# A change to a kernel

A Trainium2 kernel in raw Bass. Each change is traced through the code before it is run; then its result is given, and at the end why.

## The inputs

From the reference program:

~~~python
D_MODEL = 1024
BATCH = 1
SEQ = 256
DEPTH = 2
DEC_BATCH = 8
DEC_SEQ = 8
PAST_LEN = 2048
PAGE_SIZE = 128
MIX_WIDTH = D_MODEL
SGU_HEADS = 4
SGU_WIDTH = MIX_WIDTH // 2
SGU_HEAD_DIM = SGU_WIDTH // SGU_HEADS
CHUNK = 128
POOL_WINDOWS = (2, 4, 8, 16)
POOL_GROUPS = len(POOL_WINDOWS)
POOL_WIDTH = MIX_WIDTH - SGU_WIDTH
POOL_GROUP_DIM = POOL_WIDTH // POOL_GROUPS
POOL_BUF = max(POOL_WINDOWS) - 1
IN_WIDTH = 2 * SGU_WIDTH + POOL_WIDTH
D_FF = 7 * D_MODEL // 2
N_EXPERTS = 8
TOP_K = 2
N_DENSE = (DEPTH + 1) // 2
N_MOE = DEPTH // 2
EPS = 1e-6
kernel_name = 'hybrid_sgu_pool_adaln_decoder_step'
_drawn_inputs = setup_inputs
def setup_inputs(seed: int = 0) -> dict:
    key = jax.random.key(seed)
    ks = jax.random.split(key, 32)
    f32 = jnp.float32
    nrm = lambda k, shape, s: jax.random.normal(k, shape, f32) * s
    gain = lambda k, shape: 1.0 + nrm(k, shape, 0.02)
    return {
        'x_prompt': nrm(ks[0], (BATCH, SEQ, D_MODEL), 1.0),
        'x_sample': nrm(ks[1], (DEC_BATCH, DEC_SEQ, D_MODEL), 1.0),
        'state_pool': nrm(ks[2], (DEPTH, DEC_BATCH, POOL_BUF, POOL_WIDTH), 1.0),
        'c_prompt': nrm(ks[3], (BATCH, D_MODEL), 1.0),
        'c_sample': nrm(ks[4], (DEC_BATCH, D_MODEL), 1.0),
        'norm1_g': gain(ks[5], (DEPTH, D_MODEL)),
        'norm2_g': gain(ks[6], (DEPTH, D_MODEL)),
        'ada_w': nrm(ks[7], (DEPTH, D_MODEL, 6 * D_MODEL), 0.5 * D_MODEL ** -0.5),
        'ada_b': nrm(ks[8], (DEPTH, 6 * D_MODEL), 0.02),
        'w_in': nrm(ks[9], (DEPTH, D_MODEL, IN_WIDTH), D_MODEL ** -0.5),
        'v_norm_g': gain(ks[10], (DEPTH, SGU_WIDTH)),
        'v_norm_b': nrm(ks[11], (DEPTH, SGU_WIDTH), 0.02),
        'sgu_w': nrm(ks[12], (DEPTH, SGU_HEADS, CHUNK, CHUNK), CHUNK ** -0.5),
        'sgu_b': 1.0 + nrm(ks[13], (DEPTH, SGU_HEADS, CHUNK), 0.1),
        'pool_w': nrm(ks[14], (DEPTH, POOL_GROUPS, POOL_GROUP_DIM, POOL_GROUP_DIM), POOL_GROUP_DIM ** -0.5),
        'pool_scale': 1.0 + nrm(ks[15], (DEPTH, POOL_WIDTH), 0.1),
        'branch_a_g': gain(ks[16], (DEPTH, SGU_WIDTH)),
        'branch_b_g': gain(ks[17], (DEPTH, POOL_WIDTH)),
        'w_out': nrm(ks[18], (DEPTH, MIX_WIDTH, D_MODEL), MIX_WIDTH ** -0.5),
        'ffn_w1': nrm(ks[19], (N_DENSE, D_MODEL, D_FF), D_MODEL ** -0.5),
        'ffn_w3': nrm(ks[20], (N_DENSE, D_MODEL, D_FF), D_MODEL ** -0.5),
        'ffn_w2': nrm(ks[21], (N_DENSE, D_FF, D_MODEL), D_FF ** -0.5),
        'router_w': nrm(ks[22], (N_MOE, D_MODEL, N_EXPERTS), D_MODEL ** -0.5),
        'moe_w1': nrm(ks[23], (N_MOE, N_EXPERTS, D_MODEL, D_FF), D_MODEL ** -0.5),
        'moe_w3': nrm(ks[24], (N_MOE, N_EXPERTS, D_MODEL, D_FF), D_MODEL ** -0.5),
        'moe_w2': nrm(ks[25], (N_MOE, N_EXPERTS, D_FF, D_MODEL), D_FF ** -0.5),
        'final_g': gain(ks[26], (D_MODEL,)),
    }
def setup_inputs(seed=0):
    import zlib
    import numpy as np
    out = dict(_drawn_inputs(seed))
    spreads = {}
    factors = {'norm2_g': 3.449,
     'v_norm_g': 2.907,
     'v_norm_b': 2.82,
     'branch_a_g': 6.145,
     'branch_b_g': 6.316,
     'final_g': 2.777}
    for name, (base, spread) in spreads.items():
        noise = np.random.default_rng([zlib.crc32(name.encode()), seed]).standard_normal(out[name].shape)
        drawn = base * np.exp(spread * noise) if base else spread * noise
        out[name] = __import__('jax').numpy.asarray(drawn.astype(out[name].dtype))
    for name, factor in factors.items():
        out[name] = (out[name] * factor).astype(out[name].dtype)
    return out
~~~

## The kernel

This version passes the check below. Parts that the changes do not touch are left out, as marked.

~~~python
from contextlib import ExitStack
import numpy as np
import concourse.bass as bass
import concourse.mybir as mybir
F32 = mybir.dt.float32
F32R = mybir.dt.float32r
I32 = mybir.dt.int32
U32 = mybir.dt.uint32
ALU = mybir.AluOpType
ACT = mybir.ActivationFunctionType
AX = mybir.AxisListType
P = 128
D = 1024
KD = D // P
DEPTH = 2
NP_TOK = 256
NSEQ = 8
TS = 8
NS_TOK = NSEQ * TS
T = NP_TOK + NS_TOK
VBLK = (0, P, T - P)
BLK = [P, P, NS_TOK]
NBLK = len(BLK)
ROWS = 1 + NSEQ
NMOD = 6 * KD
# ... lines 26 to 28 left out
BUF = 15
# ... lines 30 to 32 left out
B = 512
KB = B // P
# ... lines 35 to 40 left out
SPL = 3
# ... lines 42 to 47 left out
GROUPS = [(0, 0, 4), (0, 0, 4), (0, 1, 8), (0, 2, 8), (1, 0, 8), (1, 1, 8), (1, 2, 8)]
GROUP_AT = [sum(n for _, _, n in GROUPS[:g]) for g in range(len(GROUPS) + 1)]
FIRST_A, FIRST_B = 0, 1
SELF_A, SELF_B = [2, 5], [3, 6]
# ... lines 52 to 65 left out
START, START_S = {}, {}
# ... lines 67 to 69 left out
        for _ in range(part[1]):
# ... lines 71 to 75 left out
        for _ in range(part[2]):
# ... lines 77 to 81 left out
S_IN = [START_S["in", l] for l in range(DEPTH)]
S_OUT = [START_S["out", l] for l in range(DEPTH)]
S_FFN = START_S["ffn", 0]
# ... lines 85 to 106 left out
def write_program(nc, ctx, d, o):
# ... lines 108 to 116 left out
    w_hi = sb("w_hi", [P, SPL, KB, B], F32R)
    w_lo = sb("w_lo", [P, SPL, KB, B], F32R)
# ... lines 119 to 135 left out
    (h_hi, h_lo, g_hi, g_lo), (xs_hi, xs_lo, gt_hi, gt_lo, gt2_hi, gt2_lo, slot_sel, scale_row, shift_row) = views(
        "split", F32R,
        [(KD, T), (KD, T), (KB, T), (KB, T)],
        [(KD, P), (KD, P), (KB, P), (KB, P), (KB, P), (KB, P), (D,), (D,), (D,)])
# ... lines 140 to 143 left out
    hf = sb("hf", [P, KD, T])
# ... lines 145 to 148 left out
    mod = sb("mod", [P, DEPTH, NMOD, ROWS])
    gain = sb("gain", [P, DEPTH, 2, KD, ROWS])
# ... lines 151 to 153 left out
    ones = sb("ones", [P, P])
# ... lines 155 to 240 left out
    ps = ctx.enter_context(nc.psum_tensor("ps", [P, 8, 512], F32))
    raw_in = [sem(f"raw_in{i}") for i in range(RAW)]
    hi_ready = sem("hi_ready")
    lo_ready = sem("lo_ready")
    split_used = sem("split_used")
    plain_used = sem("plain_used")
# ... lines 247 to 250 left out
    buf_in = sem("buf_in")
# ... lines 252 to 258 left out
    pool_step = sem("pool_step")
    dve = sem("dve")
    act_c = sem("act_c")
    prep_tr = sem("prep_tr")
    prep_cp = sem("prep_cp")
# ... lines 264 to 269 left out
    row_sq = sem("row_sq")
# ... lines 271 to 275 left out
    affine = sem("affine")
    hhi = sem("hhi")
    h_ready = sem("h_ready")
# ... lines 279 to 378 left out
    def _(sp):
        def load(u, src, dst=None):
            if u >= RAW:
                plain, n = KIND[u - RAW]
                sp.wait_ge(plain_used if plain else lo_ready, n + 1)
            sp.dma_start(raw[:, u % RAW] if dst is None else dst, src).then_inc(raw_in[u % RAW], 16)
        def load_ada(g, i0, i1):
            l, part, _ = GROUPS[g]
# ... lines 387 to 419 left out
        def load_next_mixer():
# ... lines 421 to 423 left out
            load_ada(SELF_A[1], 6, 8)
# ... lines 425 to 442 left out
        sp.wait_ge(plain_used, GROUP_AT[NEXT + 1])
        with sp.Fori(1, NSTEP) as s:
            for j, src in enumerate(dyn_units(*w, s)):
                sp.wait_ge(lo_ready, s * 6 + (S_FFN + 4 - 6 + j - RAW + 1))
# ... lines 447 to 456 left out
        for j, (wide, narrow) in enumerate(((scale_row, scale_s), (shift_row, shift_s), (gt2p, gt2s[0:NS_TOK]))):
            by_row = d['mod_rows'][j].rearrange("(k r) c -> r k c", r=ROWS)
            sp.dma_start(wide.rearrange("p (k c) -> p k c", c=P), by_row[0].partition_broadcast(P)).then_inc(rows_in, 16)
            for b in range(NSEQ):
                sp.dma_start(narrow[b * TS:(b + 1) * TS].rearrange("p (k c) -> p k c", c=P),
                             by_row[1 + b].partition_broadcast(TS)).then_inc(rows_in, 16)
        def load_item(i, e):
            w = (d['moe_w1'][0, e], d['moe_w3'][0, e], d['moe_w2'][0, e])
            def put(j, src, s=None):
                n = i * N_FFN + (S_MOE + j - RAW + 1)
                sp.wait_ge(lo_ready, n if s is None else n + s * 6)
# ... lines 468 to 476 left out
        sp.wait_ge(plain_used, n_plain)
# ... lines 478 to 495 left out
    def _(gp):
# ... lines 497 to 501 left out
        def load_layer(l):
            gp.dma_start(pw[:], d['pool_w'][l].rearrange("g c e -> c g e")).then_inc(layer_in, 16)
            gp.dma_start(g_bias[:].rearrange("p h t -> p (h t)"),
                         d['sgu_b'][l].rearrange("h t -> (h t)").partition_broadcast(P)).then_inc(layer_in, 16)
            gp.dma_start(vng[:], d['v_norm_g'][l].partition_broadcast(P)).then_inc(layer_in, 16)
            gp.dma_start(vnb[:], d['v_norm_b'][l].partition_broadcast(P)).then_inc(layer_in, 16)
# ... lines 508 to 512 left out
        g.memset(ones[:], 1.0)
        step(g.memset(eps[:], EPS))
        g.nop().then_inc(const, 1)
        g.affine_select(out=below[:], in_=ones[:], compare_op=ALU.is_gt, fill=0.0, base=0,
# ... lines 517 to 520 left out
        step(g.tensor_copy(pidx[:], idx_now[:].bitcast(I32)))
        g.memset(pp[:, :, 0:PADP], 0.0)
        g.memset(tok_ss[:], 1.0)
        g.memset(tok_sd[:], 1.0)
        g.memset(upto[:], 0.0)
        g.memset(run0[:], 0.0)
        g.memset(run1[:], 0.0)
# ... lines 528 to 541 stand in the diff
            ssrc = sp_[:, l]
            for j, w in enumerate(WIN):
                sdst, half = (wsb if j % 2 else wsa), w // 2
                ins = g.tensor_tensor(sdst[:, j:, :, w - 1:], ssrc[:, j:, :, w - 1:],
                                      ssrc[:, j:, :, w - 1 - half:BUF + TS - half], ALU.add)
                if j < 3:
                    step(ins)
                ssrc = sdst
            ins.then_inc(win_s, 1)
            if l == 0:
                for j in range(DEPTH):
                    gp.dma_start(o[3][j, :, 0:BUF - TS, :], d['state_pool'][j, :, TS:BUF, :]).then_inc(stored, 16)
                gp.wait_ge(prep_cp, 5)
# ... lines 555 to 562 left out
            gp.dma_start(o[2][l, 0], pst[NS_TOK:NS_TOK + BUF]).then_inc(stored, 16)
            gp.dma_start(o[3][l, :, BUF - TS:, :], pst[0:NS_TOK]).then_inc(stored, 16)
            if l + 1 < DEPTH:
                gp.wait_ge(ya_done, l + 1)
                gp.wait_ge(pool_mm, H * (l + 1))
                load_layer(l + 1)
# ... lines 569 to 573 left out
        for k in range(0, KD, 2):
            gp.wait_ge(x_new, 2 * KD // 2 + k // 2 + 1)
            g.tensor_tensor(xs_scaled[:, k:k + 2, :].rearrange("p k (b t) -> p k b t", t=TS),
                            x[:, k:k + 2, NP_TOK:T].rearrange("p k (b t) -> p k b t", t=TS),
                            gain[:, 1, 1, k:k + 2, 1:ROWS].unsqueeze(3).to_broadcast([P, 2, NSEQ, TS]),
# ... lines 579 to 630 left out
        gp.wait_ge(lo_ready, n_items * N_FFN + (S_MOE - 4))
# ... lines 632 to 636 left out
    def _(act):
        a = nc.scalar
        cur = [0]
        def hi(s, n=None):
            u = U_OF_SPLIT[s]
            act.wait_ge(raw_in[u % RAW], 16 * (u // RAW + 1))
            if s >= SPL:
                act.wait_ge(split_used, s - SPL + 1)
            a.activation(w_hi[:, s % SPL], raw[:, u % RAW], ACT.Copy).then_inc(hi_ready, 1)
        def hi_loop(u0, s0, j, t, per):
            act.wait_ge(raw_in[(u0 + j) % RAW], t * 16 + 16 * ((u0 + j) // RAW + 1))
            act.wait_ge(split_used, per + (s0 + j - SPL + 1))
            a.activation(w_hi[:, (s0 + j) % SPL], raw[:, (u0 + j) % RAW], ACT.Copy).then_inc(hi_ready, 1)
# ... lines 650 to 661 left out
        def ada_rows(g):
            act.wait_ge(plain_used, GROUP_AT[g + 1])
# ... lines 664 to 666 left out
        def std(n, bank, width):
            act.wait_ge(ssum, n + 1)
            a.activation(stdt[:], ps[:, bank, 0:T], ACT.Sqrt, scale=1.0 / width, bias=eps[:]).then_inc(std_ready, 1)
        def first_std():
            act.wait_ge(x_in, 16 * N_X)
            for b in range(NBLK):
                n = BLK[b]
                if b:
                    act.wait_ge(row_sq, b)
                a.activation(x_sq[0:n, 0:D], xtok[0:n, b, :], ACT.Square,
                             accum_out=v_mv[0:n, b, 0:1]).then_inc(row_sq, 1)
            act.wait_ge(row_sq, NBLK)
            act.wait_ge(zeroed, 1)
            a.activation(v_std[:, 0:2], v_mv[:, 0:2, 0], ACT.Sqrt, scale=1.0 / D, bias=eps[:])
            a.activation(v_std[0:NS_TOK, 2:3], v_mv[0:NS_TOK, 2, 0:1], ACT.Sqrt, scale=1.0 / D,
                         bias=eps[0:NS_TOK]).then_inc(std_ready, 1)
        def norm_std(l, which):
            n = 2 * l + which
            for k in range(0, KD, 2):
                if n == 1 and k == 0:
                    hi_to(S_FFN + 2)
                if n == 2 and k == 0:
                    a.activation(etop[:, 0:1], eps[:], ACT.Sqrt)
                    hi_to(S_IN[1] + 1)
                act.wait_ge(x_new, 4 * (n - 1) + k // 2 + 1)
                a.activation(sq[:, k:k + 2, :], x[:, k:k + 2, :], ACT.Square).then_inc(sq_ready, 1)
            std(4 * l + 3 * which, 0, D)
        def norm_affine(l, which):
            n = 2 * l + which
            for b in range(KD // 2):
                act.wait_ge(scaled, 4 * n + b + 1)
                for k in (2 * b, 2 * b + 1):
# ... lines 699 to 713 stand in the diff
                act.wait_ge(mixed, n_mix + k // 2 + 1)
                a.activation(h_hi[:, k0 + k:k0 + k + 2, 0:T], hf[:, k0 + k:k0 + k + 2, :], ACT.Copy).then_inc(mixed_hi, 1)
        def yb_copy(l, gi):
            act.wait_ge(pool_mm, H * l + gi + 1)
            a.activation(yb[:, gi, :], ps[:, POOL_BANK[gi], 0:T], ACT.Copy,
                         scale=vec[:, l, R_PS + gi:R_PS + gi + 1]).then_inc(yb_done, 1)
        def p_copies(l, used):
            act.wait_ge(split_used, used)
            a.activation(pp[:, :, PADP:], ps[:, 0:H, 0:NP_TOK], ACT.Copy).then_inc(p_out, 1)
            for gi in range(H):
                a.activation(sp_[:, l, gi, :, BUF:], ps[:, gi, NP_TOK:T].rearrange("p (b t) -> p b t", t=TS),
                             ACT.Copy)
            a.activation(sps[:, :, 0:NS_TOK], ps[:, 0:H, NP_TOK:T], ACT.Copy)
            a.activation(sps[:, :, NS_TOK:], ps[:, 0:H, NP_TOK - BUF:NP_TOK], ACT.Copy).then_inc(p_out, 1)
# ... lines 728 to 733 left out
        def pool_norm(l):
# ... lines 735 to 738 left out
            a.activation(v_std[:], v_mv[:, :, 1], ACT.Sqrt, bias=eps[:]).then_inc(v_sd, 1)
# ... lines 740 to 744 left out
        def project_in_first():
            s = S_IN[0]
# ... lines 747 to 749 left out
            act.wait_ge(split_used, s + 4)
# ... lines 751 to 755 left out
            ada_rows(SELF_A[0])
            act.wait_ge(prep_tr, 13)
            pool_norm(0)
        def project_in_next():
            s = S_IN[1]
            hi_to(s + 2)
            ada_rows(SELF_A[1])
# ... lines 763 to 768 left out
            act.wait_ge(split_used, s + 4)
            act.wait_ge(h_ready, 12)
# ... lines 771 to 775 left out
        def mixer(l):
            act.wait_ge(split_used, S_IN[l] + N_IN)
# ... lines 778 to 793 left out
            hi_to(S_OUT[l] + N_OUT)
            if l == 0:
                hi_to(S_FFN + 1)
        def norm(l, which):
            norm_std(l, which)
            norm_affine(l, which)
# ... lines 800 to 811 stand in the diff
        def ffn_silu(used):
            act.wait_ge(split_used, used)
            a.activation(silu_t[:], ps[:, 0:KB, 0:T], ACT.Silu).then_inc(f_silu, 1)
        def ffn_hi(used, mul, out=g_hi):
            act.wait_ge(split_used, used)
            act.wait_ge(f_mul, mul)
# ... lines 818 to 840 left out
        ffn_hi(s1 + 34, 7, h_hi)
# ... lines 842 to 855 left out
        a.activation(tok_sb[:], tok_ss[:, 0, :], ACT.Identity, scale=1.0 / D, bias=eps[:]).then_inc(tok_sq, 1)
        for b in range(NBLK):
            tok_square(b, 1)
        for b in range(NBLK):
            n = BLK[b]
            act.wait_ge(tok_sq, NBLK + 2 + b)
            a.activation(tok_sd[0:n, b:b + 1], tok_ss[0:n, 1, b:b + 1], ACT.Sqrt, scale=1.0 / D,
                         bias=tok_sb[0:n, b:b + 1]).then_inc(tok_std, 1)
# ... lines 864 to 867 left out
        for half in range(2):
            cols = slice(half * HALF, (half + 1) * HALF)
            for b in range(NBLK):
                n = BLK[b]
                act.wait_ge(xg_done, half * NBLK + b + 1)
                a.activation(htok[0:n, b, cols], htok[0:n, b, cols], ACT.Copy,
                             scale=tok_rs[0:n, b:b + 1]).then_inc(xg_scaled, 1)
# ... lines 875 to 889 left out
        def e_item(i, last):
            def e_up(j, s=None):
                k = i * N_FFN if s is None else i * N_FFN + s * 6
                turn = i * (N_FFN // RAW) if s is None else i * (N_FFN // RAW) + s
                hi_loop(U_MOE, S_MOE, j, turn, k)
            def e_silu_step(s):
                act.wait_ge(split_used, i * N_FFN + (S_MOE + 2) if s is None else i * N_FFN + s * 6 + (S_MOE - 2 + 2))
                act.wait_ge(e_mu, i * NSTEP + 1 if s is None else i * NSTEP + s + 1)
# ... lines 898 to 913 left out
            act.wait_ge(split_used, i * N_FFN + (S_MOE + N_FFN - 4))
            if last:
                gt_split(i * NSTEP + NSTEP, gt2_hi)
                e_up(N_FFN - 1)
                for c in range(2):
                    act.wait_ge(split_used, i * N_FFN + (S_MOE + N_FFN - 1 + c))
# ... lines 920 to 926 left out
            act.wait_ge(split_used, i * N_FFN + (S_MOE + N_FFN - 1))
            act.wait_ge(y_free, i + 1)
            a.activation(e_y[:, 0:B], ps[:, 3, :], ACT.Copy)
            act.wait_ge(split_used, i * N_FFN + (S_MOE + N_FFN))
# ... lines 931 to 939 left out
        def y_norm(b):
# ... lines 941 to 944 left out
            a.activation(y_sd[0:n, b:b + 1], y_ss[0:n, b:b + 1], ACT.Sqrt, scale=1.0 / D,
                         bias=eps[0:n]).then_inc(y_std, 1)
# ... lines 947 to 949 left out
    def _(ve):
# ... lines 951 to 957 left out
        def lo(s):
            u = U_OF_SPLIT[s]
            ve.wait_ge(hi_ready, s + 1)
            v.tensor_tensor(w_lo[:, s % SPL], raw[:, u % RAW], w_hi[:, s % SPL].bitcast(F32),
                            ALU.subtract).then_inc(lo_ready, 1)
        def lo_loop(u0, s0, j, per):
            ve.wait_ge(hi_ready, per + (s0 + j + 1))
            v.tensor_tensor(w_lo[:, (s0 + j) % SPL], raw[:, (u0 + j) % RAW], w_hi[:, (s0 + j) % SPL].bitcast(F32),
                            ALU.subtract).then_inc(lo_ready, 1)
        def lo_to(s):
            while cur[0] < s:
                lo(cur[0])
                cur[0] += 1
# ... lines 971 to 975 left out
        ve.wait_ge(prep_tr, 1)
        ve.wait_ge(c_zero, 1)
        v.tensor_copy(cT[:, :, 0:ROWS],
                      ps[:, 0, 0:KD * ROWS].rearrange("p (k r) -> p k r", r=ROWS)).then_inc(prep_cp, 1)
        for k in range(KD):
            ve.wait_ge(prep_tr, 2 + k)
# ... lines 982 to 989 left out
        ve.wait_ge(prep_tr, 10)
        v.tensor_copy(vec[:], ps[:, 1, 0:DEPTH * NV].rearrange("p (l n) -> p l n", n=NV)).then_inc(prep_cp, 1)
        def buffers_in(l):
            ve.wait_ge(prep_tr, 11 + l)
            v.tensor_copy(sp_[:, l, :, :, 0:BUF],
                          ps[:, 7, 0:H * NSEQ * BUF].rearrange("p (g b r) -> p g b r", g=H, r=BUF)).then_inc(prep_cp, 1)
        def gates_in():
            ve.wait_ge(prep_tr, 13)
            v.tensor_copy(gw[:, 0], ps[:, 4, :].rearrange("p (h t) -> p h t", t=P))
            v.tensor_copy(gs[:], ps[:, 6, :].rearrange("p (l h t) -> p l h t", l=DEPTH, t=NS_TOK))
            v.tensor_copy(gw[:, 1], ps[:, 5, :].rearrange("p (h t) -> p h t", t=P)).then_inc(prep_cp, 1)
        def ada_add(g):
            ve.wait_ge(row_tr, g + 1)
            l, part, _ = GROUPS[g]
            chunks = slice(2 * KD * part, 2 * KD * (part + 1))
            biases = vec[:, l, R_ADAB + 2 * KD * part:R_ADAB + 2 * KD * (part + 1)]
            if g > FIRST_B:
                rows = ps[:, TURN_BANK[g], :].rearrange("p (m j r) -> p j m r", m=4, j=4)[:, :, :, 0:ROWS]
                v.tensor_tensor(mod[:, l, chunks, :].rearrange("p (j m) r -> p j m r", m=4), rows,
# ... lines 1009 to 1012 left out
            out = mod[:, l, chunks, :].rearrange("p (c h m) r -> p h c m r", c=2, h=2)[:, g]
            bias = biases.rearrange("p (c h m) -> p h c m", c=2, h=2)[:, g]
            step(v.tensor_tensor(out, rows[:, 0, :, :, 0:ROWS], bias.unsqueeze(3).to_broadcast([P, 2, 4, ROWS]), ALU.add))
            v.tensor_tensor(out, out, rows[:, 1, :, :, 0:ROWS], ALU.add).then_inc(mod_add, 1)
        def first_gain(half):
            ve.wait_ge(mod_add, half + 1)
            k = 4 * half
            step(v.scalar_tensor_tensor(out=gain[:, 0, 0, k:k + 4], in0=mod[:, 0, KD + k:KD + k + 4, :], scalar=1.0,
                                        in1=vec[:, 0, R_N1 + k:R_N1 + k + 4].unsqueeze(2).to_broadcast([P, 4, ROWS]),
                                        op0=ALU.add, op1=ALU.mult))
        def ada_gain(l, which):
# ... lines 1024 to 1026 left out
            step(v.scalar_tensor_tensor(out=gain[:, l, which], in0=mod[:, l, c:c + KD, :], scalar=1.0,
# ... lines 1028 to 1032 left out
        def norm_scale(k):
            step(v.tensor_tensor(hf[:, k:k + 2, :], x[:, k:k + 2, :],
                                 rstd[:].unsqueeze(1).to_broadcast([P, 2, T]), ALU.mult))
        def norm(l, which):
            n = 2 * l + which
            if n:
                norm_rstd(l, which)
            def scale_pair(b):
                k = 2 * b
                if n:
                    norm_scale(k)
                smp_v = hf[:, k:k + 2, NP_TOK:T].rearrange("p k (b t) -> p k b t", t=TS)
                gn = gain[:, l, which, k:k + 2, 1:ROWS].unsqueeze(3).to_broadcast([P, 2, NSEQ, TS])
# ... lines 1046 to 1051 stand in the diff
                ve.wait_ge(hhi, 4 * n + b + 1)
                ve.wait_ge(scaled, 4 * n + b + 1)
                v.tensor_tensor(h_lo[:, k:k + 2, 0:T], hf[:, k:k + 2, :], h_hi[:, k:k + 2, 0:T].bitcast(F32),
                                ALU.subtract).then_inc(h_ready, 1)
            if n == 0:
                for half in range(2):
                    ada_add(half)
# ... lines 1059 to 1069 stand in the diff
            lo_pair(0)
            scale_pair(2)
            lo_pair(1)
            scale_pair(3)
            lo_pair(2)
            lo_pair(3)
        def v_stats(l):
# ... lines 1077 to 1085 left out
        def v_normed(l):
# ... lines 1087 to 1091 left out
                cols = slice((j % H) * P, (j % H + 1) * P)
                ins = v.tensor_scalar(v_norm[:, j // H, cols], v_gelu[:, j // H, cols], v_mv[:, j, 0:1],
                                      v_rstd[:, j:j + 1], ALU.subtract, ALU.mult)
            step(ins)
            step(v.tensor_tensor(v_norm[:], v_norm[:], vng[:].unsqueeze(1).to_broadcast([P, NBLK, HALF]),
                                 ALU.mult))
            v.tensor_tensor(v_norm[:], v_norm[:], vnb[:].unsqueeze(1).to_broadcast([P, NBLK, HALF]),
# ... lines 1099 to 1106 stand in the diff
            v_stats(0)
            gates_in()
            lo_to(s + 6)
            v_normed(0)
            ada_add(SELF_A[0])
            branch_scale(0, 2, yb, H, R_BG)
        def project_in_next():
            s = S_IN[1]
            lo_to(s + 2)
            ada_add(SELF_A[1])
            lo_to(s + 3)
            pooled(1)
            lo_to(s + 5)
            v_stats(1)
            lo_to(s + 6)
            v_normed(1)
            branch_scale(1, 6, yb, H, R_BG)
        def pooled(l):
            ve.wait_ge(p_out, 2 * (l + 1))
            n, src = PADP + NP_TOK, pp
# ... lines 1127 to 1131 left out
            for j, w in enumerate(WIN):
# ... lines 1133 to 1136 left out
                v.scalar_tensor_tensor(out=djs[:, j, :, BUF:], in0=wss[:, j, :, BUF:], scalar=1.0 / w,
                                       in1=sp_[:, l, j, :, BUF:], op0=ALU.mult, op1=ALU.subtract)
# ... lines 1139 to 1144 left out
        def branch_scale(l, n_std, src, k0, row):
            ve.wait_ge(std_ready, n_std)
            step(v.reciprocal(rstd[:], stdt[:]))
            for k in range(H):
                ins = v.scalar_tensor_tensor(out=hf[:, k0 + k, :], in0=src[:, k, :],
# ... lines 1150 to 1153 left out
        def branch_lo(k0, n_mix):
            for k in range(0, H, 2):
                ve.wait_ge(mixed_hi, n_mix + k // 2 + 1)
                v.tensor_tensor(h_lo[:, k0 + k:k0 + k + 2, 0:T], hf[:, k0 + k:k0 + k + 2, :],
                                h_hi[:, k0 + k:k0 + k + 2, 0:T].bitcast(F32), ALU.subtract).then_inc(h_ready, 1)
        def mixer(l):
            if l:
# ... lines 1161 to 1163 left out
                v.tensor_tensor(rwg[:], rw[:], gain[:, 1, 1, :, 0:1].to_broadcast([P, KD, E]),
                                ALU.mult).then_inc(gain_ready, 1)
            lo_to(S_OUT[l] + 1)
            branch_lo(H, 4 * l)
            lo_to(S_OUT[l] + 2)
            ve.wait_ge(gate_mm, l + 1)
            gated = hf[:, 0:H, :]
            v.tensor_tensor(gated[:, :, 0:NP_TOK].rearrange("p h (n t) -> p h n t", t=P),
                            ps[:, 0:H, 0:NP_TOK].rearrange("p h (n t) -> p h n t", t=P),
                            g_bias[:].unsqueeze(2).to_broadcast([P, H, 2, P]), ALU.add)
            step(v.tensor_tensor(gated[:, :, NP_TOK:T].rearrange("p h (n t) -> p h n t", t=TS),
                                 ps[:, 0:H, NP_TOK:T].rearrange("p h (n t) -> p h n t", t=TS),
                                 g_bias[:, :, 0:TS].unsqueeze(2).to_broadcast([P, H, NSEQ, TS]), ALU.add))
            v.tensor_tensor(uT[:], uT[:], gated, ALU.mult).then_inc(ya_done, 1)
            lo_to(S_OUT[l] + 3)
# ... lines 1179 to 1184 left out
        def residual_part(l, mod_chunk, k, src):
            gt = mod[:, l, mod_chunk + k:mod_chunk + k + 2, :]
            for q in range(2):
                v.scalar_tensor_tensor(out=x[:, k + q, 0:NP_TOK], in0=src[:, q, 0:NP_TOK], scalar=gt[:, q, 0:1],
                                       in1=x[:, k + q, 0:NP_TOK], op0=ALU.mult, op1=ALU.add)
            step(v.tensor_tensor(smp[:].rearrange("p k (b t) -> p k b t", t=TS),
                                 src[:, :, NP_TOK:T].rearrange("p k (b t) -> p k b t", t=TS),
                                 gt[:, :, 1:ROWS].unsqueeze(3).to_broadcast([P, 2, NSEQ, TS]), ALU.mult))
            step(v.tensor_tensor(x[:, k:k + 2, NP_TOK:T], x[:, k:k + 2, NP_TOK:T], smp[:], ALU.add))
        def residual(l, mod_chunk, k, src):
            gt = mod[:, l, mod_chunk + k:mod_chunk + k + 2, :]
            for q in range(2):
                v.scalar_tensor_tensor(out=x[:, k + q, 0:NP_TOK], in0=src[:, q, 0:NP_TOK], scalar=gt[:, q, 0:1],
                                       in1=x[:, k + q, 0:NP_TOK], op0=ALU.mult, op1=ALU.add)
            if pairs[0]:
                ve.wait_ge(x_new, pairs[0])
            step(v.tensor_tensor(smp[:].rearrange("p k (b t) -> p k b t", t=TS),
                                 src[:, :, NP_TOK:T].rearrange("p k (b t) -> p k b t", t=TS),
                                 gt[:, :, 1:ROWS].unsqueeze(3).to_broadcast([P, 2, NSEQ, TS]), ALU.mult))
            v.tensor_tensor(x[:, k:k + 2, NP_TOK:T], x[:, k:k + 2, NP_TOK:T], smp[:], ALU.add).then_inc(x_new, 1)
            pairs[0] += 1
        def rows_half(half):
            ve.wait_ge(rows_in, 16 * 3 * (1 + NSEQ))
# ... lines 1208 to 1214 left out
        def project_out(l):
            s = S_OUT[l]
            lo_to(s + 4)
            for c in range(2):
# ... lines 1219 to 1224 left out
                for m in (0, 2):
                    if c and m == 0:
                        ve.wait_ge(half_out, l + 1)
                    else:
                        ve.wait_ge(split_used, s + 3 + c)
# ... lines 1230 to 1239 left out
        def ffn_mul(used, n):
            ve.wait_ge(split_used, used)
# ... lines 1242 to 1247 left out
        def ffn_add(c, used, own):
            ve.wait_ge(split_used, used)
# ... lines 1250 to 1281 left out
        ve.wait_ge(split_used, s1 + 37)
        for k in range(0, KB, 2):
            residual(0, 5 * KD, k, ps[:, k:k + 2, :])
        for k in range(KB, KD, 2):
            if k == KB:
                ve.wait_ge(half_down, 1)
            else:
                ve.wait_ge(split_used, s1 + 38)
# ... lines 1290 to 1414 left out
        def e_item(i, last, first=False):
            def e_lo_unit(j, s=None):
                lo_loop(U_MOE, S_MOE, j, i * N_FFN if s is None else i * N_FFN + s * 6)
            def e_mul(s):
                if s is None:
                    ve.wait_ge(split_used, i * N_FFN + (S_MOE + 4))
                    ve.wait_ge(e_si, i * NSTEP + 1)
                else:
                    ve.wait_ge(split_used, i * N_FFN + s * 6 + (S_MOE - 2 + 4))
# ... lines 1424 to 1505 left out
        y_scale(1)
        y_scale(2)
    @block.tensor
    def _(pe):
        t_ = nc.tensor
        def mm3(out, a_hi, a_lo, b_hi, b_lo, first_, last_):
# ... lines 1512 to 1518 stand in the diff
        ins.then_inc(prep_tr, 1)
        def ada(g, i0, i1):
            n_units = GROUPS[g][2]
            for i in range(i0, i1):
                if i == 0 and g > FIRST_B:
                    pe.wait_ge(row_out, g)
                u = U_OF_PLAIN[GROUP_AT[g] + i]
                pe.wait_ge(raw_in[u % RAW], 16 * (u // RAW + 1))
                if g <= FIRST_B:
                    pe.wait_ge(half_in[u % RAW], 16 * (u // RAW + 1))
                for j in range(4):
                    k = 2 * i + j // 2 if g <= FIRST_B else i
                    ins = t_.matmul(ps[QROWS * j:QROWS * (j + 1), ROW_BANK[g], :], cT[:, k, :], raw[:, u % RAW, j, :],
                                    start=(i == 0), stop=(i == n_units - 1))
                ins.then_inc(plain_used, 1)
# ... lines 1534 to 1536 left out
                pe.wait_ge(mod_add, g)
            for m in range(4):
                ins = t_.transpose(ps[:, TURN_BANK[g], m * P:(m + 1) * P], modrow[:, m * P:(m + 1) * P], ident[:])
            ins.then_inc(row_tr, 1)
        def sum_squares(n_sq, k0, k1, bank, of=sq):
            for k in range(k0, k1):
                if k % 2 == 0:
# ... lines 1544 to 1549 stand in the diff
                pe.wait_ge(x_cp, k - 1)
            for b in range(NBLK):
                n = BLK[b]
                ins = t_.transpose(ps[:, 2 + k % 2, b * P:b * P + n], xtok[0:n, b, k * P:(k + 1) * P], ident[0:n, 0:n])
            ins.then_inc(prep_tr, 1)
        pe.wait_ge(prep_cp, 1)
        ada(FIRST_A, 0, 2)
# ... lines 1557 to 1559 left out
        ins.then_inc(prep_tr, 1)
        pe.wait_ge(diag_ready, 1)
        for b in range(NBLK):
            n = BLK[b]
            ins = t_.matmul(ps[:, 0, b * P:b * P + n], ones[0:n, :], diag[0:n, b, 0:n], start=True, stop=True)
        ins.then_inc(ssum, 1)
        ada(FIRST_A, 2, 4)
        pe.wait_ge(prep_cp, 2)
        ada_tr(FIRST_A)
        def buffer_tr(l):
            if l == 0:
                pe.wait_ge(buf_in, 16)
                pe.wait_ge(mod_add, FIRST_B + 1)
            else:
                pe.wait_ge(prep_cp, 3)
            n = NSEQ * BUF
            for gi in range(H):
                ins = t_.transpose(ps[:, 7, gi * n:(gi + 1) * n], buf_raw[0:n, l, gi * P:(gi + 1) * P], ident[0:n, 0:n])
            ins.then_inc(prep_tr, 1)
        def gates_tr():
            pe.wait_ge(aux_in, 16 * 2 * NSEQ)
# ... lines 1581 to 1588 left out
            ins.then_inc(prep_tr, 1)
        def unit(s):
            pe.wait_ge(lo_ready, s + 1)
            return w_hi[:, s % SPL], w_lo[:, s % SPL]
        def in_products(l, j, w, k):
            (r, c), (wh, wl) = IN_ORDER[l][j], w
            kk = r * KB + k
            if c == 1:
                for b in range(NBLK):
                    tk = slice(VBLK[b], VBLK[b] + P)
                    ins = mm3(ps[:, 4 + b, :], h_hi[:, kk, tk], h_lo[:, kk, tk], wh[:, k, :], wl[:, k, :],
                              kk == 0, kk == KD - 1)
                return ins
            for m in range(4):
                mc = slice(m * P, (m + 1) * P)
                out = ps[:, m, 0:T]
                t_.matmul(out, wh[:, k, mc], h_hi[:, kk, 0:T], start=(kk == 0), stop=False)
# ... lines 1606 to 1643 stand in the diff
            for gi in range(3):
                mix_pool(0, gi)
            ada(SELF_A[0], 4, 6)
            pe.wait_ge(yb_done, 1)
            state_rows(0)
            pe.wait_ge(yb_done, 2)
            mix_pool(0, 3)
            gates_tr()
            ada(SELF_A[0], 6, 8)
            w = unit(s + 4)
            pe.wait_ge(st_cp, 1)
            pe.wait_ge(yb_done, H)
            for k in range(KB):
                ins = in_products(0, 4, w, k)
            ins.then_inc(split_used, 1)
            pe.wait_ge(prep_cp, 5)
            ada_tr(SELF_A[0])
            ada(SELF_B[0], 0, 4)
            sum_squares(0, 0, H, 4, uT)
            w = unit(s + 5)
            for k in range(KB):
                ins = in_products(0, 5, w, k)
            ins.then_inc(split_used, 1)
        def project_in_next():
            s = S_IN[1]
            for j in range(N_IN):
                if j == 1:
                    ada(SELF_A[1], 6, 8)
                if j >= 2:
                    ada(SELF_B[1], 2 * j - 4, 2 * j - 2)
                if j == 2:
                    pe.wait_ge(mod_add, SELF_A[1] + 1)
# ... lines 1676 to 1691 left out
                w = unit(s + j)
                for k in range(KB):
                    if j == 1 and k == 2:
                        ada_tr(SELF_A[1])
                    if j < 2:
                        pe.wait_ge(h_ready, 12 + (KB * j + k) // 2 + 1)
                    ins = in_products(1, j, w, k)
                ins.then_inc(split_used, 1)
# ... lines 1700 to 1703 left out
        def mix_gate(l, h):
# ... lines 1705 to 1707 left out
            ins = t_.matmul(ps[:, h, NP_TOK:T], v_norm[NS_TOK:P, 2, hc], gs[NS_TOK:P, l, h, :], start=True, stop=True)
            if h == H - 1:
                ins.then_inc(gate_mm, 1)
        def mix_pool(l, gi):
            dj, djs = (wb, wsb) if gi % 2 == 0 else (wa, wsa)
            out = ps[:, POOL_BANK[gi], :]
            t_.matmul(out[:, 0:NP_TOK], pw[:, gi, :], dj[:, gi, PADP:], start=True, stop=True)
            t_.matmul(out[:, NP_TOK:T], pw[:, gi, :], djs[:, gi, :, BUF:], start=True, stop=True).then_inc(pool_mm, 1)
        def mod_rows():
# ... lines 1717 to 1719 left out
            for k in range(KD):
                ins = t_.matmul(ps[0:ROWS, 6, 3 * P:3 * P + E], mod[:, 1, 3 * KD + k, :], rw[:, k, :], start=(k == 0),
                                stop=(k == KD - 1))
            ins.then_inc(rows_tr, 1)
        def mixer(l):
            if l:
                ada_tr(SELF_B[1])
            else:
                ada(SELF_B[0], 4, 6)
# ... lines 1729 to 1731 left out
            for h in range(H):
# ... lines 1733 to 1735 left out
                if l == 0 and h == 0:
                    ada(SELF_B[0], 6, 8)
# ... lines 1738 to 1768 left out
        def project_out(l):
# ... lines 1770 to 1773 left out
            else:
                pe.wait_ge(mod_add, SELF_A[0] + 1)
                pe.wait_ge(row_out, SELF_B[0] + 1)
            for q, (r, c) in enumerate(OUT_ORDER):
                wh, wl = unit(s + q)
# ... lines 1779 to 1781 left out
                pe.wait_ge(h_ready, 12 * l + (6 if r else 8))
                def product(k, m):
                    kk = r * KB + k
# ... lines 1785 to 1806 left out
                ins.then_inc(split_used, 1)
# ... lines 1808 to 1814 left out
        def up(wh, wl, r, bank0, fresh=False, turn=None):
            for k in range(KB):
                kk = r * KB + k
                if turn is not None and k == 2:
                    ada_tr(turn)
                if fresh:
                    pe.wait_ge(h_ready, 8 + kk // 2 + 1)
# ... lines 1822 to 1827 left out
            ins.then_inc(split_used, 1)
        def down(wh, wl, bank0, gh=g_hi, gl=g_lo):
# ... lines 1830 to 1836 left out
            ins.then_inc(split_used, 1)
        def ffn_unit(j, per):
            pe.wait_ge(lo_ready, per + (S_FFN + 4 + j + 1))
# ... lines 1840 to 1868 left out
        wh, wl = unit(S_FFN + 41)
# ... lines 1870 to 1878 left out
        ins.then_inc(split_used, 1)
# ... lines 1880 to 1909 left out
        t_.matmul(ranks[:, 3 * E:4 * E], ones[last, :], chosen[last, 2, :], start=False, stop=True).then_inc(rank_mm, 1)
        keep_busy(LOGIT_BANK, 1)
        pe.wait_ge(oh0_ready, 1)
        for half in range(2):
# ... lines 1914 to 1934 left out
        def e_item(i, first=False):
            def e_unit(j, s=None):
                k = i * N_FFN if s is None else i * N_FFN + s * 6
                pe.wait_ge(lo_ready, k + (S_MOE + j + 1))
                return w_hi[:, (S_MOE + j) % SPL], w_lo[:, (S_MOE + j) % SPL]
            def e_up(w, r, bank):
                for k in range(KB):
                    kk = r * KB + k
                    ins = mm3(ps[:, bank, :], xs_hi[:, kk, :], xs_lo[:, kk, :], w[0][:, k, :], w[1][:, k, :],
                              kk == 0, kk == KD - 1)
                ins.then_inc(split_used, 1)
# ... lines 1946 to 1950 left out
            def e_down(w, c, first_, last_, gh=gt_hi, gl=gt_lo):
# ... lines 1952 to 1954 left out
                ins.then_inc(split_used, 1)
# ... lines 1956 to 2017 left out
~~~

## The check

Each version is built for the chip and then run in the instruction-level simulator with its race detector on. The run must end, and the outputs must be finite and agree with the reference within bounds. A version can fail by a data race, a semaphore race, a deadlock, NaN or inf, wrong values, a read of memory that it has not written, or a refusal by the build. The simulator fills memory that was never written with NaN and refuses most reads of bytes that still belong to an earlier tile.

## Change 1, to the kernel above

~~~diff
--- before.py
+++ after.py
@@ -528,14 +528,16 @@
         g.memset(run2[:], 0.0)
         g.memset(logit[:], 0.0).then_inc(zeroed, 1)
         g.memset(idx_now[:], 0).then_inc(y_free, 1)
-        gp.wait_ge(plain_used, GROUP_AT[FIRST_B + 1])
-        gp.dma_start(buf_raw[0:NSEQ * BUF], d['state_pool'].rearrange("l b r c -> (b r) l c")).then_inc(buf_in, 16)
-        load_layer(0)
+        gp.wait_ge(prep_tr, 9)
+        gp.wait_ge(row_sq, NBLK)
         step(g.memset(gs_raw, 0.0))
         for b in range(NSEQ):
             for l in range(DEPTH):
                 gp.dma_start(gs_raw[b * TS:(b + 1) * TS, l * H:(l + 1) * H, NS_TOK + b * TS:NS_TOK + (b + 1) * TS],
                              d['sgu_w'][l, :, 0:TS, 0:TS].rearrange("h t s -> t h s")).then_inc(aux_in, 16)
+        gp.wait_ge(plain_used, GROUP_AT[FIRST_B + 1])
+        gp.dma_start(buf_raw[0:NSEQ * BUF], d['state_pool'].rearrange("l b r c -> (b r) l c")).then_inc(buf_in, 16)
+        load_layer(0)
         gp.wait_ge(prep_cp, 4)
         for l in range(DEPTH):
             gp.wait_ge(p_out, 2 * (l + 1))
@@ -699,15 +701,11 @@
                     a.activation(hf[:, k, 0:NP_TOK], hf[:, k, 0:NP_TOK], ACT.Identity,
                                  scale=gain[:, l, which, k, 0:1],
                                  bias=mod[:, l, 3 * KD * which + k, 0:1]).then_inc(affine, 1)
-                act.wait_ge(affine, 8 * n + 2 * b + 2)
+                act.wait_ge(affine, 8 * (n - 1) + 2 * b + 2)
                 a.activation(h_hi[:, 2 * b:2 * b + 2, 0:T], hf[:, 2 * b:2 * b + 2, :], ACT.Copy).then_inc(hhi, 1)
-        def first_affine(b0):
+        def first_hi(b0):
             for b in range(b0, b0 + 2):
                 act.wait_ge(scaled, b + 1)
-                for k in (2 * b, 2 * b + 1):
-                    a.activation(hf[:, k, 0:NP_TOK], hf[:, k, 0:NP_TOK], ACT.Identity,
-                                 scale=gain[:, 0, 0, k, 0:1], bias=mod[:, 0, k, 0:1]).then_inc(affine, 1)
-                act.wait_ge(affine, 2 * b + 2)
                 a.activation(h_hi[:, 2 * b:2 * b + 2, 0:T], hf[:, 2 * b:2 * b + 2, :], ACT.Copy).then_inc(hhi, 1)
         def mix_hi(l, k0, n_mix):
             for k in range(0, H, 2):
@@ -800,12 +798,12 @@
         first_std()
         ada_rows(FIRST_A)
         hi_to(S_IN[0] + 1)
-        first_affine(0)
+        first_hi(0)
         hi_to(S_IN[0] + 2)
         ada_rows(FIRST_B)
         act.dma_start(gw_raw, d['sgu_w'].rearrange("l h t s -> t (l h) s")).then_inc(gw_in, 16)
         hi_to(S_IN[0] + 3)
-        first_affine(2)
+        first_hi(2)
         project_in_first()
         mixer(0)
         norm(0, 1)
@@ -1046,6 +1044,10 @@
                 sh = mod[:, l, 3 * KD * which + k:3 * KD * which + k + 2, 1:ROWS].unsqueeze(3).to_broadcast(
                     [P, 2, NSEQ, TS])
                 step(v.tensor_tensor(smp_v, smp_v, gn, ALU.mult))
+                if n == 0:
+                    for q in (k, k + 1):
+                        v.tensor_scalar(hf[:, q, 0:NP_TOK], hf[:, q, 0:NP_TOK], gain[:, 0, 0, q, 0:1],
+                                        mod[:, 0, q, 0:1], ALU.mult, ALU.add)
                 v.tensor_tensor(smp_v, smp_v, sh, ALU.add).then_inc(scaled, 1)
             def lo_pair(b):
                 k = 2 * b
@@ -1059,11 +1061,9 @@
                     first_gain(half)
                     scale_pair(2 * half)
                     scale_pair(2 * half + 1)
-                    lo_to(S_IN[l] + 1 + 2 * half)
                     lo_pair(2 * half)
                     lo_pair(2 * half + 1)
-                    if half == 0:
-                        lo_to(S_IN[l] + 2)
+                    lo_to(S_IN[l] + 2 + half)
                 return
             scale_pair(0)
             scale_pair(1)
@@ -1099,8 +1099,8 @@
                             ALU.add).then_inc(v_done, 1)
         def project_in_first():
             s = S_IN[0]
+            lo_to(s + 4)
             buffers_in(0)
-            lo_to(s + 4)
             buffers_in(1)
             pooled(0)
             lo_to(s + 5)
@@ -1512,7 +1512,11 @@
             t_.matmul(out, a_hi, b_hi, start=first_, stop=False)
             t_.matmul(out, a_hi, b_lo, start=False, stop=False)
             return t_.matmul(out, a_lo, b_hi, start=False, stop=last_)
+        def warm(n):
+            for _ in range(n):
+                t_.matmul(ps[:, 7, 0:P], ones[:], ones[:], start=True, stop=True)
         pe.wait_ge(const, 1)
+        warm(5)
         pe.wait_ge(act_c, 1)
         for k in range(KD):
             ins = t_.transpose(ps[:, 0, k * ROWS:(k + 1) * ROWS], cs_row[:, k * P:(k + 1) * P], ident[0:ROWS, 0:ROWS])
@@ -1544,6 +1548,7 @@
                     pe.wait_ge(sq_ready, n_sq + (k - k0) // 2 + 1)
                 ins = t_.matmul(ps[:, bank, 0:T], ones[:], of[:, k, :], start=(k == k0), stop=(k == k1 - 1))
             ins.then_inc(ssum, 1)
+        warm(6)
         pe.wait_ge(x_in, 16 * N_X)
         for k in range(KD):
             if k >= 2:
@@ -1606,38 +1611,51 @@
                 t_.matmul(out, wh[:, k, mc], h_lo[:, kk, 0:T], start=False, stop=False)
                 ins = t_.matmul(out, wl[:, k, mc], h_hi[:, kk, 0:T], start=False, stop=(kk == KD - 1))
             return ins
+        def p_pass(r, wt, ht, first_, last_, ready=None):
+            for k in range(KB):
+                kk = r * KB + k
+                if ready is not None:
+                    pe.wait_ge(ready, kk // 2 + 1)
+                for m in range(4):
+                    ins = t_.matmul(ps[:, m, 0:T], wt[:, k, m * P:(m + 1) * P], ht[:, kk, 0:T],
+                                    start=(first_ and k == 0), stop=(last_ and k == KB - 1))
+            return ins
         def project_in_first():
             s = S_IN[0]
-            w = unit(s)
-            for k in range(KB):
-                if k >= 2:
-                    ada(FIRST_B, k - 2, k - 1)
-                pe.wait_ge(h_ready, k // 2 + 1)
-                ins = in_products(0, 0, w, k)
-            ins.then_inc(split_used, 1)
-            ada(FIRST_B, 2, 4)
+            wh, wl = w_hi[:, s % SPL], w_lo[:, s % SPL]
+            pe.wait_ge(hi_ready, s + 1)
+            p_pass(0, wh, h_hi, True, False, hhi)
+            ada(FIRST_B, 0, 1)
+            p_pass(0, wh, h_lo, False, False, h_ready)
+            ada(FIRST_B, 1, 2)
+            pe.wait_ge(lo_ready, s + 1)
+            p_pass(0, wl, h_hi, False, False).then_inc(split_used, 1)
+            ada(FIRST_B, 2, 3)
             w = unit(s + 1)
             for k in range(KB):
                 if k == 1:
+                    ada(FIRST_B, 3, 4)
+                if k == 2:
                     ada_tr(FIRST_B)
                 ins = in_products(0, 1, w, k)
             ins.then_inc(split_used, 1)
-            w = unit(s + 2)
+            wh, wl = w_hi[:, (s + 2) % SPL], w_lo[:, (s + 2) % SPL]
+            pe.wait_ge(hi_ready, s + 3)
+            p_pass(1, wh, h_hi, False, False, hhi)
+            p_pass(1, wh, h_lo, False, False, h_ready)
+            pe.wait_ge(lo_ready, s + 3)
+            p_pass(1, wl, h_hi, False, True).then_inc(split_used, 1)
+            w = unit(s + 3)
             buffer_tr(0)
             for k in range(KB):
+                if k == 1:
+                    buffer_tr(1)
                 if k == 2:
-                    buffer_tr(1)
-                pe.wait_ge(h_ready, 2 + k // 2 + 1)
-                ins = in_products(0, 2, w, k)
-            ins.then_inc(split_used, 1)
-            pe.wait_ge(prep_cp, 4)
-            ada(SELF_A[0], 0, 2)
-            w = unit(s + 3)
-            for k in range(KB):
-                if k == 2:
-                    ada(SELF_A[0], 2, 4)
+                    pe.wait_ge(prep_cp, 4)
+                    ada(SELF_A[0], 0, 2)
                 ins = in_products(0, 3, w, k)
             ins.then_inc(split_used, 1)
+            ada(SELF_A[0], 2, 4)
             pe.wait_ge(p_out, 2)
             pe.wait_ge(d_done, 1)
             pe.wait_ge(layer_in, 64)
~~~

### Trace

1. Inventory, in diff order.
 - Pool: the `gs_raw` memset and the `aux_in` DMAs move ahead of the `buf_raw` load and `load_layer(0)`. They now wait on `prep_tr` 9 and `row_sq` NBLK.
 - ACT: `norm_affine` waits `8 * (n - 1) + 2 * b + 2`. `first_affine` becomes `first_hi`, without the affine.
 - DVE `scale_pair`: for n == 0, two `tensor_scalar` on `hf[:, q, 0:NP_TOK]`.
 - DVE: `lo_to` moves after the `lo_pair` calls; `lo_to(s + 4)` moves before `buffers_in(0)`.
 - PE: `warm` writes bank 7 from `ones`, 5 and then 6 times.
 - PE: `p_pass` splits units 0 and 2 into three passes over banks 0-3; the `ada` and `buffer_tr` calls move.

2. Pool waits. `prep_tr` gets 1 from the `cs_row` transposes and 8 from the k loop over `xtok`, so 9 means every `xtok` transpose is complete. `row_sq` gets one increment per block and reaches 3 after the last Square, which reads `xtok` and writes `x_sq`. Can Pool block here for ever? ACT needs `zeroed` only after `row_sq` reaches NBLK, and Pool raises `zeroed` before the new waits. PE needs `const`, `act_c`, `x_in` and `x_cp`, none of which the printed lines place behind the new waits. No cycle there.

3. Which bytes `gs_raw` overlays is among the left-out lines. The two new waits retire the readers of `xtok` and the writer of `x_sq`. The old gate, `plain_used` 8, stood earlier in the queue and now follows. Nothing printed shows another owner of those bytes. `buf_raw` and `load_layer(0)` keep `plain_used` 8 in front of them, and PE gets there without them: `buffer_tr(0)`, the first `buf_in` wait, follows `ada(FIRST_B, 3, 4)`.

4. Affine counts. With n = 0 removed, n = 1 produces increments 1..8 and waits 2, 4, 6, 8; n = 2 produces 9..16 and waits 10..16. `8 * (n - 1)` matches.

5. New DVE affine. Operands are fp32 SBUF with two fp32 `[P, 1]` scalars, a form `v_normed` also uses, and the two scalars share a dtype as the Trainium skill's Vector page requires. Are the scalars written? `first_gain(half)` waits `mod_add` half+1 and ends in a `step`, giving gain chunks 4·half..4·half+3. `ada_add(half)` writes mod chunks c·8 + half·4 + m, so shifts 0..3 for half 0 and 4..7 for half 1. Pairs 0,1 use q = 0..3 and pairs 2,3 use q = 4..7, so both are covered. `hf` itself is produced for n = 0 in left-out lines before this point; the sample multiply already reads the same rows of it.

6. Does `scaled` cover the affine? The order is multiply with step, two `tensor_scalar`, then the sample add with `then_inc(scaled, 1)`. The skill calls the VectorE queue strict FIFO, so the increment on the last operation follows its predecessors, as with the three copies of `gates_in`. `first_hi` waits `scaled` b+1 before reading both parts. The add writes only the sample columns, disjoint from the affine's.

7. Order on DVE and ACT, taking s as 0.
 - DVE, half 0: pairs 0,1 scaled; `lo_pair` 0,1 need `hhi` 1,2; `lo` 0 and 1 need `hi_ready` 1,2.
 - ACT: `hi` 0, `first_hi(0)`, `hi` 1, `ada_rows(FIRST_B)` on `plain_used` 8, `hi` 2, `first_hi(2)`.
 - PE: `hi_ready` 1 and `hhi` 1,2; `ada` B0; `h_ready` 1,2; B1; `lo_ready` 1; `split_used` 1; B2; `unit(1)` on `lo_ready` 2; at k=1 B3 brings `plain_used` to 8; at k=2 `ada_tr(FIRST_B)`.
 - DVE, half 1: waits `row_tr` 2, then scales pairs 2,3. ACT's `first_hi(2)` gives `hhi` 3,4; `lo_pair` 2,3 give `h_ready` 3,4; then `lo` 2. PE unit 2 needs exactly these.
 No loop closes.

8. Raw ring. `hi_loop` advances one turn of 16 per step of six units, so RAW is 6. Can moving B3 behind `unit(1)` starve the loader? Unit s1's load needs the unit six places back, if there is one. With four A units, s0 and four B units around it, that unit is no later than an early B, which PE consumes before `unit(1)`. For s3, at most four SELF_A units stand between s2 and s3, so the unit six back is s2 or older. It closes for any order near the consumption order.

9. Split slots. `hi(3)` rewrites slot 0 and waits `split_used` 1, now raised by the last matmul of the third pass. PE matmuls complete in program order, per the skill's TensorE page, so all three passes are finished. Reading `w_hi` before `lo` is safe: `hi_ready` is on the ACT write, and DVE only reads it.

10. Accumulation. `start` holds only for pass one of r = 0 at k = 0, once for each bank m; `stop` only in the last pass of r = 1. The three products match the old triple. Output is 320 fp32 per bank, under 512. Could `p_pass` overwrite an earlier reader of banks 0-3? `hhi` 1 follows `scaled` 1 on DVE, behind the `cT`, `x` and `vec` copies and `ada_add(0)`.

11. Bank of the FIRST_B rows. The group now stays open while unit 1 writes banks 4-6 at k=0. Before the change, ACT read those rows while unit 1's k=0 could be writing 4-6 and banks 0-3 held sums, so the passing layout leaves bank 7. B0 follows `hhi` 1, hence `ada_add(0)`, so a turn bank shared with FIRST_A has been read too.

12. `warm` in bank 7. `ones` is memset before the stepped `eps` memset, and `const` follows on the nop, so the wait on `const` covers it. Shape is 128x128 fp32. No reader of bank 7 exists that early, and later writers are on the same in-order PE.

13. Unit 3 handshake. `lo_to(4)` on DVE needs `hi` 3, which needs `split_used` 1. PE passes `unit(3)`, then `buffer_tr(0)` on `buf_in` 16 and `mod_add` 2, giving `prep_tr` 11. DVE `buffers_in(0)` gives `prep_cp` 3. PE at k=1 runs `buffer_tr(1)`, giving 12; DVE gives `prep_cp` 4; PE at k=2 passes and runs `ada` SA0, SA1 in the bank freed. Had `buffers_in(0)` stayed first, DVE would block before `lo` 3 while PE waited for it; the swap removes that.

14. Weighing. Counts, slots and bank order all close. The riskiest access is the earlier `gs_raw` memset and its DMAs; `gp.wait_ge(prep_tr, 9)` with `gp.wait_ge(row_sq, NBLK)` closes it for the `xtok`/`x_sq` users, with the overlay itself left out. Should it overlay something else, a data race would come first. The forecast is a pass.

Verdict before the run: it passes the check (chance of passing: 80 in 100).

### Result

The version passed the check. It also gave the right result on a Trainium2 chip.

## Why change 1 passed

A near version failed with a data race:

~~~text
RaceCondition: Single-core race (core 0)
WRITE(plain) without proper synchronization with prior op READ(plain) which is Activation instruction #11, but this WRITE is only synchronized with Activation instructions through #1.
Prior Instruction I-809 : ACT Activation wait:S[row_sq]>=1 out=[dt.float32@plain_set:[[8000, 128], [1, 1024]], dt.float32@v_mv_set+2:[[24, 128], [1, 1]]] in=[dt.float32@plain_set+2304:[[8000, 128], [1, 1024]], 0, 1, 0] func=ActivationFunctionType.Square  update:S[row_sq]++1
Current Instruction I-585 :  PL Memset wait:S[prep_tr]>=9 out=[dt.float32@plain_set+2816:[[8000, 128], [1, 1024]]] mode=Const constant=0  update:S[pool_step]++1
~~~

From that version to this one:

~~~diff
--- before.py
+++ after.py
@@ -530,4 +530,5 @@
         g.memset(idx_now[:], 0).then_inc(y_free, 1)
         gp.wait_ge(prep_tr, 9)
+        gp.wait_ge(row_sq, NBLK)
         step(g.memset(gs_raw, 0.0))
         for b in range(NSEQ):
~~~

The riskiest edit is in Pool's hunk: `step(g.memset(gs_raw, 0.0))` moves ahead of the `plain_used` wait. The views that place `gs_raw` are left out, but the near version's message shows what they share. The memset I-585 writes `plain_set+2816`, 1024 wide. The Square I-809 reads `plain_set+2304`, 1024 wide. It waits `row_sq` 1, so it is block 1 of `xtok`. Read as elements, 512 columns (2816 to 3327) are common; block 2 would, by the same stride, meet the memset too.

In the near version the only wait was `prep_tr` 9. That count is one `cs_row` increment plus eight from the `xtok` transposes, so it retires PE's reads. It says nothing of ACT's reads: the message calls the memset synchronized with Activation only through #1, while the Square is #11.

The line that differs, `gp.wait_ge(row_sq, NBLK)`, adds them. Each Square increments `row_sq`, so 3 means all three have read `xtok`. No deadlock follows, because `zeroed` is raised earlier on Pool and ACT needs it only after the third Square.

The rule comes from the message: a write must be ordered after every earlier reader on each engine. Before the change, `plain_used` 8 gave that order, since PE's FIRST_B work followed `h_ready`, hence ACT's first norm.

The trace in hindsight. Steps 2, 3 and 14 decided it: they named the `gs_raw` memset as the riskiest access and closed it with `prep_tr` 9 for the transposes and `row_sq` NBLK for the Squares.

Step 3 left the overlay open; the near version's message settles that `gs_raw` shares bytes with `xtok`. The printed `x_sq` range, `plain_set` 0 to 1023, does not meet the memset.

Step 8's ring order, step 5's first write of `hf` and step 11's bank 7 rest on left-out lines or inference; the pass shows no fault there on this run. Step 13 also explains why `lo_to(s + 4)` had to precede `buffers_in(0)`; no run with `buffers_in(0)` first and the new PE order is shown.

To carry over. When a write into an overlaid buffer is moved earlier, list every engine that still reads the old bytes and find a wait for each: here a count on PE's transposes did not cover ACT's Squares of the same `xtok`.
